# Rework of how the seven-product scheme's right-hand sums are formed: buffer assignment, block loads, and moving the sixth sum from VectorE to accumulating DMAs

A Trainium2 kernel in raw Bass, reviewed for correctness before it was run.

## The reference

~~~python
import jax, jax.numpy as jnp
from jax import lax
import numpy as np
D_MODEL = 1024
BATCH = 1
SEQ = 512
DEPTH = 2
PLE_DIM = 256
EPS = 1e-6
A_GROUPS = 8
A_WIDTH = D_MODEL
CONV_WIDTH = 3
B_GROUPS = 8
B_WIDTH = D_MODEL
B_GDIM = B_WIDTH // B_GROUPS
B_CHUNK = 128
EVEN_IN = 4 * A_WIDTH + 3 * B_WIDTH
EVEN_MIX = A_WIDTH + B_WIDTH
EVEN_SPLITS = [A_WIDTH, 2 * A_WIDTH, 3 * A_WIDTH, 4 * A_WIDTH,
               4 * A_WIDTH + B_WIDTH, 4 * A_WIDTH + 2 * B_WIDTH]
C_HEADS = 8
C_DQK = D_MODEL // C_HEADS
C_DV = 2 * D_MODEL // C_HEADS
C_QK = C_HEADS * C_DQK
C_WIDTH = C_HEADS * C_DV
C_CHUNK = 128
ODD_IN = 2 * C_QK + 3 * C_WIDTH + 2 * C_HEADS
ODD_SPLITS = [C_QK, 2 * C_QK, 2 * C_QK + C_WIDTH, 2 * C_QK + 2 * C_WIDTH, 2 * C_QK + 3 * C_WIDTH]
N_EVEN = (DEPTH + 1) // 2
N_ODD = DEPTH // 2
kernel_name = 'hybrid_conv_gmlp_mlstm_trunk'
def rmsnorm(x, g):
    xf = x.astype(jnp.float32)
    y = xf * lax.rsqrt(jnp.mean(xf * xf, axis=-1, keepdims=True) + EPS)
    return (y * g.astype(jnp.float32)).astype(x.dtype)
def layernorm(x, g, b):
    xf = x.astype(jnp.float32)
    mu = jnp.mean(xf, axis=-1, keepdims=True)
    xc = xf - mu
    y = xc * lax.rsqrt(jnp.mean(xc * xc, axis=-1, keepdims=True) + EPS)
    return (y * g.astype(jnp.float32) + b.astype(jnp.float32)).astype(x.dtype)
def causal_short_conv(z, w):
    seq = z.shape[1]
    zp = jnp.pad(z, ((0, 0), (CONV_WIDTH - 1, 0), (0, 0)))
    out = w[CONV_WIDTH - 1] * z
    for j in range(CONV_WIDTH - 1):
        out = out + w[j] * zp[:, j:j + seq]
    return out
def conv_gmlp_mixer(xn, w_in, conv_w, ln_g, ln_b, w_s, b_s, w_out):
    bsz, seq, _ = xn.shape
    n_chunks = seq // B_CHUNK
    proj = xn @ w_in
    a_b, a_c, a_x, a_gate, b_u, b_v, b_gate = jnp.split(proj, EVEN_SPLITS, axis=-1)
    y_a = a_b * causal_short_conv(a_c * a_x, conv_w) * jax.nn.silu(a_gate)
    v = layernorm(b_v, ln_g, ln_b).reshape(bsz, n_chunks, B_CHUNK, B_GROUPS, B_GDIM)
    causal = jnp.tril(jnp.ones((B_CHUNK, B_CHUNK), dtype=bool))
    w_causal = jnp.where(causal, w_s, jnp.zeros_like(w_s))
    s = jnp.einsum('gts,bnsgc->bntgc', w_causal, v) + b_s[None, None, :, :, None]
    y_b = b_u * s.reshape(bsz, seq, B_WIDTH) * jax.nn.silu(b_gate)
    return jnp.concatenate([y_a, y_b], axis=-1) @ w_out
def mlstm_mixer(xn, w_in, b_if, mh_g, w_out):
    bsz, seq, _ = xn.shape
    nc, L, H = seq // C_CHUNK, C_CHUNK, C_HEADS
    f32 = jnp.float32
    proj = xn @ w_in
    q, k, v, o, z, gif = jnp.split(proj, ODD_SPLITS, axis=-1)
    gif = gif.astype(f32) + b_if.astype(f32)
    i_pre = gif[..., :H].reshape(bsz, nc, L, H)
    log_f = jax.nn.log_sigmoid(gif[..., H:]).reshape(bsz, nc, L, H)
    q = q.astype(f32).reshape(bsz, nc, L, H, C_DQK) * (C_DQK ** -0.5)
    k = k.astype(f32).reshape(bsz, nc, L, H, C_DQK)
    v = v.astype(f32).reshape(bsz, nc, L, H, C_DV)
    b = jnp.cumsum(log_f, axis=2)
    g = b[:, :, -1]
    a = g[:, :, None] - b + i_pre
    def chunk_step(carry, xs):
        c_st, n_st, m_st = carry
        k_c, v_c, a_c, g_c = xs
        m_new = jnp.maximum(g_c + m_st, jnp.max(a_c, axis=1))
        decay = jnp.exp(g_c + m_st - m_new)
        w = jnp.exp(a_c - m_new[:, None])
        c_new = decay[..., None, None] * c_st + jnp.einsum('blh,blhk,blhv->bhkv', w, k_c, v_c)
        n_new = decay[..., None] * n_st + jnp.einsum('blh,blhk->bhk', w, k_c)
        return (c_new, n_new, m_new), (c_st, n_st, m_st)
    init = (jnp.zeros((bsz, H, C_DQK, C_DV), f32), jnp.zeros((bsz, H, C_DQK), f32),
            jnp.zeros((bsz, H), f32))
    xs = (jnp.moveaxis(k, 1, 0), jnp.moveaxis(v, 1, 0), jnp.moveaxis(a, 1, 0), jnp.moveaxis(g, 1, 0))
    _, (c_all, n_all, m_all) = lax.scan(chunk_step, init, xs)
    c_all = jnp.moveaxis(c_all, 0, 1)
    n_all = jnp.moveaxis(n_all, 0, 1)
    m_all = jnp.moveaxis(m_all, 0, 1)
    bt = jnp.moveaxis(b, 3, 2)
    it = jnp.moveaxis(i_pre, 3, 2)
    causal = jnp.tril(jnp.ones((L, L), dtype=bool))
    d = jnp.where(causal, bt[..., :, None] - bt[..., None, :] + it[..., None, :], -jnp.inf)
    m_inter = bt + m_all[..., None]
    m_t = jnp.maximum(m_inter, jnp.max(d, axis=-1))
    p_mat = jnp.exp(d - m_t[..., None]) * jnp.einsum('bnthk,bnshk->bnhts', q, k)
    inter_scale = jnp.exp(m_inter - m_t)
    num = (inter_scale[..., None] * jnp.einsum('bnthk,bnhkv->bnhtv', q, c_all)
           + jnp.einsum('bnhts,bnshv->bnhtv', p_mat, v))
    den = inter_scale * jnp.einsum('bnthk,bnhk->bnht', q, n_all) + jnp.sum(p_mat, axis=-1)
    hc = num / jnp.maximum(jnp.abs(den), jnp.exp(-m_t))[..., None]
    hc = hc * lax.rsqrt(jnp.mean(hc * hc, axis=-1, keepdims=True) + EPS) * mh_g.astype(f32)[:, None, :]
    hc = jnp.moveaxis(hc, 2, 3).reshape(bsz, seq, C_WIDTH).astype(xn.dtype)
    y = hc * jax.nn.sigmoid(o) * jax.nn.silu(z)
    return y @ w_out
def setup_inputs(seed: int = 0) -> dict:
    key = jax.random.key(seed)
    ks = jax.random.split(key, 20)
    def nrm(k, shape, scale):
        return scale * jax.random.normal(k, shape, jnp.float32)
    f_bias = jnp.linspace(3.0, 6.0, C_HEADS, dtype=jnp.float32)
    b_if = jnp.concatenate([nrm(ks[16], (N_ODD, C_HEADS), 0.1),
                            f_bias[None, :] + nrm(ks[17], (N_ODD, C_HEADS), 0.1)], axis=-1)
    return {
        'x': nrm(ks[0], (BATCH, SEQ, D_MODEL), 1.0),
        'p': nrm(ks[1], (DEPTH, BATCH, SEQ, PLE_DIM), 1.0),
        'pre_g': 1.0 + nrm(ks[2], (DEPTH, D_MODEL), 0.02),
        'post_g': 1.0 + nrm(ks[3], (DEPTH, D_MODEL), 0.02),
        'ple_g': 1.0 + nrm(ks[4], (DEPTH, D_MODEL), 0.02),
        'w_ple': nrm(ks[5], (DEPTH, PLE_DIM, D_MODEL), PLE_DIM ** -0.5),
        'w_ple_gate': nrm(ks[6], (DEPTH, D_MODEL, D_MODEL), D_MODEL ** -0.5),
        'even_w_in': nrm(ks[7], (N_EVEN, D_MODEL, EVEN_IN), D_MODEL ** -0.5),
        'even_conv_w': nrm(ks[8], (N_EVEN, CONV_WIDTH, A_WIDTH), CONV_WIDTH ** -0.5),
        'even_ln_g': 1.0 + nrm(ks[9], (N_EVEN, B_WIDTH), 0.02),
        'even_ln_b': nrm(ks[10], (N_EVEN, B_WIDTH), 0.02),
        'even_w_s': nrm(ks[11], (N_EVEN, B_GROUPS, B_CHUNK, B_CHUNK), B_CHUNK ** -0.5),
        'even_b_s': nrm(ks[12], (N_EVEN, B_CHUNK, B_GROUPS), 0.1),
        'even_w_out': nrm(ks[13], (N_EVEN, EVEN_MIX, D_MODEL), EVEN_MIX ** -0.5),
        'odd_w_in': nrm(ks[14], (N_ODD, D_MODEL, ODD_IN), D_MODEL ** -0.5),
        'odd_b_if': b_if,
        'odd_mh_g': 1.0 + nrm(ks[15], (N_ODD, C_HEADS, C_DV), 0.02),
        'odd_w_out': nrm(ks[18], (N_ODD, C_WIDTH, D_MODEL), C_WIDTH ** -0.5),
    }
def reference(x, p, pre_g, post_g, ple_g, w_ple, w_ple_gate, even_w_in, even_conv_w, even_ln_g,
              even_ln_b, even_w_s, even_b_s, even_w_out, odd_w_in, odd_b_if, odd_mh_g, odd_w_out):
    h = x
    for i in range(DEPTH):
        j = i // 2
        xn = rmsnorm(h, pre_g[i])
        if i % 2 == 0:
            y = conv_gmlp_mixer(xn, even_w_in[j], even_conv_w[j], even_ln_g[j], even_ln_b[j],
                                even_w_s[j], even_b_s[j], even_w_out[j])
        else:
            y = mlstm_mixer(xn, odd_w_in[j], odd_b_if[j], odd_mh_g[j], odd_w_out[j])
        h = h + rmsnorm(y, post_g[i])
        gate = jax.nn.sigmoid(rmsnorm(h, ple_g[i]) @ w_ple_gate[i])
        h = h + gate * (p[i] @ w_ple[i])
    return h
_drawn_inputs = setup_inputs
def setup_inputs(seed=0):
    import zlib
    import numpy as np
    out = dict(_drawn_inputs(seed))
    spreads = {}
    factors = {'ple_g': 28.867, 'even_ln_g': 15.351, 'even_ln_b': 15.567, 'odd_mh_g': 26.342}
    for name, (base, spread) in spreads.items():
        noise = np.random.default_rng([zlib.crc32(name.encode()), seed]).standard_normal(out[name].shape)
        drawn = base * np.exp(spread * noise) if base else spread * noise
        out[name] = __import__('jax').numpy.asarray(drawn.astype(out[name].dtype))
    for name, factor in factors.items():
        out[name] = (out[name] * factor).astype(out[name].dtype)
    return out
~~~

## The kernel before

This version passed the check below.

Parts that the change does not touch are left out, as marked.

~~~python
import concourse.bass as bass
from concourse import mybir
F32 = mybir.dt.float32
F32R = mybir.dt.float32r
ACT = mybir.ActivationFunctionType
ALU = mybir.AluOpType
P = 128
SEQ = 512
D = 1024
TILES = SEQ // P
KD = D // P
PLE = 256
WIDE = 2048
HEADS = 8
DV = 256
EPS = 1e-6
SLOT = 2048
NEVER = -1e30
UNITS = 7
ORDER_FIRST = (1, 2, 5, 6, 3, 7, 4)
ORDER = (1, 5, 6, 3, 2, 7, 4)
L_PLACE = {p: k for k, p in enumerate(ORDER)}
RING = 3
ROWS_IN = 4 * UNITS
KIND = "vaaaabb"
STEPS = [(u, p) for u in range(UNITS) for p in (ORDER if u else ORDER_FIRST)]
STEP = {what: g for g, what in enumerate(STEPS)}
LN_AT = {(1, 3): (0,), (1, 4): (1,), (2, 1): (2,), (2, 3): (3,), (3, 1): (4,), (3, 3): (5,), (4, 1): (6,),
         (4, 3): (7,)}
BX, BV, BA, BY, BZ = range(5)
B11, B12, B21, B22 = range(4)
def x_buffer(u):
    return BV if u % 2 else BX
def source(u, p):
    if p in (1, 6, 4):
        return x_buffer(u)
    if p == 7 and u == 0:
        return BV
    return {5: BA, 3: BY, 7: BY, 2: BZ}[p]
S_OUT = [0, 0]
S_PLE = [S_OUT[0] + 8, 0]
S_GATE = [S_PLE[0] + 1, 0]
S_OV0 = S_GATE[0] + 4
S_GIF = S_OV0 + 2
S_QK0 = S_GIF + 1
S_PAIR = S_QK0 + 2
S_OUT[1] = S_PAIR + 3 * 8 + 4
S_PLE[1] = S_OUT[1] + 8
S_GATE[1] = S_PLE[1] + 1
SLOTS = S_GATE[1] + 4
N_OUT = [0, 0]
N_PLE = [N_OUT[0] + 8, 0]
N_GATE = [N_PLE[0] + 8, 0]
N_OV0 = N_GATE[0] + 8
N_GIF = N_OV0 + 4
N_QK0 = N_GIF + 1
N_PAIR = N_QK0 + 4
# ... lines 58 to 60 left out
def slot_ends():
# ... lines 62 to 91 left out
    tail(1)
    return ends
HALF, PRODUCT = range(2)
SLOT_END = slot_ends()
assert len(SLOT_END) == SLOTS
A_PLE = [0, 0]
A_GATE = [8, 0]
A_OV0 = 16
A_QK0 = 20
A_PAIR = 24
A_PLE[1] = A_PAIR + 3 * 12 + 4
A_GATE[1] = A_PLE[1] + 8
V_OUT = [0, 0]
V_GIF = 8
V_PAIR = 9
V_OUT[1] = V_PAIR + 16
def trunk(nc, x, p_in, slots, g_rows, ln_rows, w_mix, b_mix, conv_w, gate_bias, head_g, out):
    base = (nc.sbuf_base + 63) // 64 * 64
    KB = 1024
    def region(at, *spec):
# ... lines 112 to 118 left out
        assert at <= nc.sbuf_usable_end, at
        return made
    W_AT = base
    R_AT = W_AT + 48 * KB
    L_AT = R_AT + 40 * KB
    H_AT = L_AT + 64 * KB
    SCALED_AT = H_AT + 16 * KB
    SQUARE_AT = SCALED_AT + 8 * KB
    Y_AT = SQUARE_AT + 4 * KB
    SMALL_AT = Y_AT + 32 * KB
# ... lines 129 to 176 left out
    def y0_tiles(first, n):
        if first < 14:
            return y0_hi[:, first:first + n], y0_lo[:, first:first + n]
        return y0_hi_end[:, first - 14:first - 14 + n], y0_lo_end[:, first - 14:first - 14 + n]
    tanh_o = g_pre[:, :].rearrange("p (f t) -> p f t", f=2)
    tanh_z = scaled[:, 0].rearrange("p (f t) -> p f t", f=2)
# ... lines 183 to 186 left out
    R_I, R_F, R_T, R_B, R_C, R_M, R_X, R_ONE = range(8)
# ... lines 188 to 190 left out
    SC_C, SC_E, SC_W, SC_D = range(4)
    bank = [nc.alloc_psum_tensor(f"bank{b}", [P, SEQ], F32) for b in range(8)]
# ... lines 193 to 240 left out
    exp_ready = sem("exp_ready")
    kw_ready = sem("kw_ready")
    probs_ready = sem("probs_ready")
    dstate_ready = sem("dstate_ready")
    state_ready = sem("state_ready")
    num_ready = sem("num_ready")
    num_used = sem("num_used")
    msq_ready = sem("msq_ready")
    hc_ready = sem("hc_ready")
    yt_ready = sem("yt_ready")
    x_raw_in = sem("x_raw_in")
    v_raw_in = sem("v_raw_in")
    y_raw_in = sem("y_raw_in")
    z_raw_in = sem("z_raw_in")
    ln_in = sem("ln_in")
    h_in = sem("h_in")
    g_pre_in = sem("g_pre_in")
    s5_sum = sem("s5_sum")
    s6_sum = sem("s6_sum")
    added_in = {5: sem("s5_added_in"), 7: sem("s7_added_in"), 4: sem("s4_added_in")}
    a_in = sem("a_raw_in")
    w7_hi_ready = sem("w7_hi_ready")
    w7_lo_ready = sem("w7_lo_ready")
    prod_done = sem("prod_done")
    first_sum = sem("first_sum")
    first_rstd = sem("first_rstd")
    first_scaled = sem("first_scaled")
    first_xt = sem("first_xt")
    lhs_hi = {p: sem(f"lhs_hi{p}") for p in (1, 2, 4, 5, 6, 3, 7)}
    lhs_lo = {p: sem(f"lhs_lo{p}") for p in (1, 2, 4, 5, 6, 3, 7)}
    full_ready = {p: sem(f"full{p}_ready") for p in (11, 21, 12, 5, 7, 6, 3)}
    b_copied = sem("b_copied")
    s5_copied = sem("s5_copied")
    c_made = sem("c_made")
    s5_made = sem("s5_made")
    a_free = sem("a_free")
    b_free = sem("b_free")
    c_free = sem("c_free")
# ... lines 279 to 303 left out
    def a_of(tp):
        return bank[tp]
    def b_of(tp):
        return bank[2 + tp]
    def c_of(tp):
        return bank[4 + tp]
    def split_done(u, p):
        return 2 * STEP[u, p] + 2
    def s5_used(u, tp):
        return 2 * (u - 1) + tp + 1
    @block.sync
    def _(sp):
# ... lines 316 to 320 left out
        def row(dst, src, done):
            sp.dma_start(dst[:, :], src.to_broadcast([P, D])).then_inc(done, 16)
        def block_in(u, row, b, landed):
            sp.dma_start(raw7[:, b], slots[4 * u + row]).then_inc(landed, 16)
        sp.dma_start(h[:, 0], x[0:P, :]).then_inc(x_in[0], 16)
        row(g_first, g_rows[0:1, :], g_in)
        sp.dma_start(h[:, 1], x[P:2 * P, :]).then_inc(x_in[1], 16)
        block_in(0, B11, BX, x_raw_in)
        for t in range(2, TILES):
            sp.dma_start(h[:, t], x[t * P:(t + 1) * P, :]).then_inc(x_in[t], 16)
        block_in(0, B21, BZ, z_raw_in)
        block_in(0, B12, BV, v_raw_in)
        block_in(0, B22, BY, y_raw_in)
        sp.dma_start(wt[:, :, :], w_mix).then_inc(const_in, 16)
        sp.dma_start(b_tok[:, :], b_mix).then_inc(const_in, 16)
        sp.dma_start(conv_sb[:, :, :], conv_w).then_inc(const_in, 16)
        sp.dma_start(head_g_sb[:, :], head_g).then_inc(const_in, 16)
        sp.dma_start(bias_sb[0:8, :], gate_bias[0:8, :]).then_inc(const_in, 16)
        sp.dma_start(bias_sb[32:40, :], gate_bias[8:16, :]).then_inc(const_in, 16)
        sp.wait_ge(first_scaled, TILES)
        sp.wait_ge(warm, 1)
        row(ln_g, ln_rows[0:1, :], ln_in)
        row(ln_b, ln_rows[1:2, :], ln_in)
        for u in range(UNITS):
            more = u + 1 < UNITS
            if more:
                sp.wait_ge(s6_sum, 2 * u + 2)
                sp.wait_ge(w7_lo_ready, split_done(u, 5))
                block_in(u + 1, B12, BA, a_in)
            if u and more:
                sp.wait_ge(w7_lo_ready, split_done(u - 1, 4))
                block_in(u + 1, B11, x_buffer(u + 1), x_raw_in)
            sp.wait_ge(w7_lo_ready, split_done(u, 2))
            if more:
                block_in(u + 1, B21, BZ, z_raw_in)
            if u == 0:
                sp.wait_ge(w7_lo_ready, split_done(0, 3))
                block_in(1, B22, BY, y_raw_in)
            sp.wait_ge(w7_lo_ready, split_done(u, 7))
            if u == 0:
                block_in(1, B11, x_buffer(1), x_raw_in)
            elif more:
                block_in(u + 1, B22, BY, y_raw_in)
            else:
                load(0, 0, wait=False)
                load(1, 1, wait=False)
        sp.wait_ge(w7_lo_ready, split_done(UNITS - 1, 4))
        def loads(first, last):
            steps = (last - first) // 2
            with sp.Fori(0, steps) as i:
                for r in range(2):
                    load(2 * i + (first + r), (first + r) % 2)
            for s in range(first + 2 * steps, last):
                load(s, s % 2)
        def tail(l):
            sp.dma_start(p_sb[:, :, :], p_in[l].rearrange("(t q) c -> q t c", q=P)).then_inc(tail_in, 16)
            row(g_post, g_rows[3 * l + 1:3 * l + 2, :], tail_in)
            row(g_ple, g_rows[3 * l + 2:3 * l + 3, :], tail_in)
        tail(0)
# ... lines 380 to 396 left out
    def _(pool):
        steps = [0]
        def link(ins):
            ins.then_inc(pool_step, 1)
            steps[0] += 1
            pool.wait_ge(pool_step, steps[0])
        link(pool.memset(ident[:, :], 0.0))
        pool.affine_select(out=ident[:, :], in_=ident[:, :], compare_op=ALU.not_equal, fill=1.0, base=0,
                           pattern=[[-1, P]], channel_multiplier=1).then_inc(ident_ready, 1)
        pool.memset(minus_half[:, :], -0.5).then_inc(const_ready, 1)
        pool.memset(eps_tile[:, :], EPS).then_inc(const_ready, 1)
        pool.wait_ge(const_ready, 2)
        def rstd_of(ready, count, first, second, dst, done):
            pool.wait_ge(ready, count)
            link(pool.tensor_tensor(dst, first, second, ALU.add))
            link(pool.tensor_scalar(dst, dst, 1.0 / D, EPS, ALU.mult, ALU.add))
            pool.tensor_tensor(dst, dst, minus_half[:, 0:1], ALU.pow).then_inc(done, 1)
        def pre(e):
            count = 2 * e + 2 if e // 4 != 1 else 12 + e - 4 + 1
            rstd_of(pre_sum, count, sums[:, 2 * e:2 * e + 1], sums[:, 2 * e + 1:2 * e + 2],
                    rstds[:, e:e + 1], pre_rstd)
        def post(l, t):
            c = 32 + 8 * l + 2 * t
            rstd_of(post_sum, 8 * l + 4 + t + 1, sums[:, c:c + 1], sums[:, c + 1:c + 2],
                    rstds[:, 16 + 4 * l + t:17 + 4 * l + t], post_rstd)
        def add_in(u, row, b, done):
            pool.dma_start(raw7[:, b], slots[4 * u + row], accum_op=ALU.add).then_inc(done, 16)
        def late_sums(u):
            pool.wait_ge(w7_lo_ready, split_done(u, 6))
            add_in(u, B21, x_buffer(u), added_in[4])
            if u == 0:
                pool.wait_ge(s5_sum, 2)
                add_in(0, B22, BV, added_in[7])
            else:
                pool.wait_ge(w7_lo_ready, split_done(u, 3))
                pool.wait_ge(s6_sum, 2 * u + 2)
                add_in(u, B12, BY, added_in[7])
            if u + 1 < UNITS:
                pool.wait_ge(a_in, 16 * (u + 1))
                add_in(u + 1, B11, BA, added_in[5])
        for t in range(TILES):
            c = 24 + 2 * t
            rstd_of(first_sum, 2 * t + 2, sums[:, c:c + 1], sums[:, c + 1:c + 2], rstds[:, 12 + t:13 + t],
                    first_rstd)
        pool.wait_ge(const_in, 16 * 6)
        pool.affine_select(out=wt[:, :, :], in_=wt[:, :, :], compare_op=ALU.is_ge, fill=0.0, base=0,
                           pattern=[[0, 8], [1, P]], channel_multiplier=-1).then_inc(wt_ready, 1)
        late_sums(0)
        for t in range(TILES):
            pool.wait_ge(ln_stats, t + 1)
            link(pool.tensor_scalar(rstds[:, 32 + t:33 + t], bn_mv[:, t, 1:2], 1.0, EPS, ALU.mult, ALU.add))
            pool.tensor_tensor(rstds[:, 32 + t:33 + t], rstds[:, 32 + t:33 + t], minus_half[:, 0:1],
                               ALU.pow).then_inc(ln_rstd, 1)
        for u in range(1, UNITS):
            late_sums(u)
        def tail_norms(l):
            e = 8 * l
            post(l, 0)
# ... lines 455 to 462 left out
        for t in range(TILES):
            pre(4 + t)
        pool.wait_ge(gated_ready, 8)
        link(pool.memset(mask[:, :], 0.0))
        pool.affine_select(out=mask[:, :], in_=mask[:, :], compare_op=ALU.is_ge, fill=NEVER, base=0,
                           pattern=[[1, P]], channel_multiplier=-1).then_inc(wt_ready, 1)
        fixed_steps = steps[0]
        with pool.Fori(0, HEADS // 2) as j:
            for a in range(2):
                pool.wait_ge(msq_ready, 2 * j + (a + 1))
                pool.tensor_tensor(msq[:, a], msq[:, a], eps_tile[:, 0:4], ALU.add).then_inc(pool_step, 1)
                pool.wait_ge(pool_step, 2 * j + (fixed_steps + a + 1))
                pool.tensor_tensor(msq[:, a], msq[:, a], minus_half[:, 0:4], ALU.pow).then_inc(head_rstd, 1)
        steps[0] += HEADS
        tail_norms(1)
    @block.scalar
    def _(act):
        def hi(s, i=0, per_step=0):
            r = s % 2
            act.wait_ge(raw_in[r], 8 * per_step * i + (8 * s + 16 - 8 * r))
            if isinstance(s, int) and s < 2:
                act.wait_ge(prod_done, 2 * (7 * UNITS - 3 + s) + 2)
            else:
                wait_slot_used(act, s - 2, i, per_step)
# ... lines 487 to 497 left out
            last.update(sem=done, n=count[id(done)])
        count = {}
        def x_high(e, t):
            for q in range(2):
                act.wait_ge(xt_ready, 2 * e + q + 1)
                act.activation(x_hi[:, 4 * q:4 * q + 4, t * P:(t + 1) * P],
                               bank[norm_bank(e, t) + q][:, :].rearrange("p (k c) -> p k c", k=4),
                               ACT.Copy).then_inc(xhi_ready, 1)
        def hi7(g):
            u, p = STEPS[g]
            if p == 1:
                act.wait_ge(x_raw_in, 16 * (u + 1))
            if p == 2:
                act.wait_ge(z_raw_in, 16 * (u + 1))
            if p == 3:
                act.wait_ge(y_raw_in, 16 * (u + 1))
            if p == 5 and u:
                act.wait_ge(added_in[5], 16 * u)
            if p in (7, 4):
                act.wait_ge(added_in[p], 16 * (u + 1))
            if g >= RING:
                act.wait_ge(prod_done, 2 * (g - RING) + 2)
            for half in range(2):
                c = slice(half * SLOT // 2, (half + 1) * SLOT // 2)
                if p == 5 and u == 0:
                    act.wait_ge(s5_sum, half + 1)
                if p == 6:
                    act.wait_ge(s6_sum, 2 * u + half + 1)
                act.activation(w7_hi[:, g % RING, c], raw7[:, source(u, p), c], ACT.Copy).then_inc(w7_hi_ready, 1)
        def x_squares(t):
            act.wait_ge(x_in[t], 16)
            for half in range(2):
                c = 24 + 2 * t + half
                square_any(h[:, t, half * SEQ:(half + 1) * SEQ], sums[:, c:c + 1], first_sum)
        def four(q):
            return q[:, :].rearrange("p (k c) -> p k c", k=4)
        def left(t, q, p, full):
            b = bank[(6 if t % 2 == 0 else 4) + q]
            at = slice((t % 2) * P, (t % 2 + 1) * P)
            act.wait_ge(first_xt, 2 * t + q + 1)
            if p:
                act.activation(l_hi[:, L_PLACE[p], :, at], four(b), ACT.Copy).then_inc(lhs_hi[p], 1)
            if full:
                dst = {11: f11, 12: f12, 21: f21}[full]
                act.activation(dst[:, :, at], four(b), ACT.Copy).then_inc(full_ready[full], 1)
        def left_sum(p, src):
# ... lines 544 to 608 left out
        def y_high(tile):
# ... lines 610 to 613 left out
            if tile < 14:
                act.wait_ge(prod_done, 2 * (7 * (UNITS - 1) + tile // 2) + 2)
            else:
                act.wait_ge(s5_free, s5_used(UNITS - 1, 1))
            act.activation(y0_tiles(tile, 1)[0], y32[:, tile:tile + 1], ACT.Copy).then_inc(yhi_ready, 1)
        for k in range(7):
# ... lines 620 to 635 left out
            if k == 0:
                left_sum(7, f21)
        for u in range(1, UNITS):
            was, now = KIND[u - 1], KIND[u]
            for k in range(7):
# ... lines 641 to 664 left out
                if was == "a" and k in (2, 4):
                    conv_copy(2 * (u - 2) + (k - 2) // 2)
                if u == UNITS - 1 and k >= 3:
                    mixed(k - 3)
                if 7 * u + k + 2 < 7 * UNITS:
                    hi7(7 * u + k + 2)
                else:
                    hi(k - 5)
                if u == UNITS - 1 and k >= 1:
                    y_high(2 * k - 2)
                    y_high(2 * k - 1)
        for tp in range(2):
            wide_tanh(UNITS - 1, 4, b_of, tp)
        def tail(l):
            s, n = S_OUT[l], N_OUT[l]
# ... lines 680 to 794 left out
        act.activation(sc[:, SC_D, 0:2].rearrange("p n h -> p (n h)"), bank[7][:, 96:112], ACT.Copy)\
           .then_inc(sc_ready, 1)
        def pair(j, more):
            s = 8 * j + S_PAIR
            def rowscale(a):
# ... lines 800 to 832 left out
            num_copy(1)
            if more:
                hi(S_PAIR + 6, j, 8)
                v_copy(j, N_PAIR + 8, 0, (0, 1))
# ... lines 837 to 850 left out
    def _(dve):
        def lo(s, i=0, per_step=0):
            r = s % 2
            if isinstance(s, int) and s < 2:
                dve.wait_ge(prod_done, 2 * (7 * UNITS - 3 + s) + 2)
            else:
                wait_slot_used(dve, s - 2, i, per_step)
# ... lines 858 to 878 left out
        def x_low(e, t):
            for q in range(2):
                dve.wait_ge(xhi_ready, 2 * e + q + 1)
                at = (slice(None), slice(4 * q, 4 * q + 4), slice(t * P, (t + 1) * P))
                dve.tensor_tensor(x_lo[at], bank[norm_bank(e, t) + q][:, :].rearrange("p (k c) -> p k c", k=4),
                                  x_hi[at].bitcast(F32), ALU.subtract).then_inc(xlo_ready, 1)
        def lo7(g):
            if g >= RING:
                dve.wait_ge(prod_done, 2 * (g - RING) + 2)
            for half in range(2):
                c = slice(half * SLOT // 2, (half + 1) * SLOT // 2)
                dve.wait_ge(w7_hi_ready, 2 * g + half + 1)
                dve.tensor_tensor(w7_lo[:, g % RING, c], raw7[:, source(*STEPS[g]), c],
                                  w7_hi[:, g % RING, c].bitcast(F32), ALU.subtract).then_inc(w7_lo_ready, 1)
        def add(u, p, dst, one, two, done):
            for half in range(2):
                c = slice(half * SLOT // 2, (half + 1) * SLOT // 2)
                dve.tensor_tensor(raw7[:, dst, c], raw7[:, one, c], raw7[:, two, c], ALU.add).then_inc(done, 1)
        def s6_add(u):
            if u:
                dve.wait_ge(added_in[5], 16 * u)
            else:
                dve.wait_ge(s5_sum, 2)
            dve.wait_ge(y_raw_in, 16 * (u + 1))
            dve.wait_ge(w7_lo_ready, split_done(u, 1))
            add(u, 6, x_buffer(u), BA, BY, s6_sum)
        def s5_add():
            dve.wait_ge(x_raw_in, 16)
            dve.wait_ge(v_raw_in, 16)
            add(0, 5, BA, BX, BV, s5_sum)
        def first_norm(t):
            dve.wait_ge(first_rstd, t + 1)
            if t >= 2:
                dve.wait_ge(first_xt, 2 * t - 2)
            dve.scalar_tensor_tensor(scaled[:, t % 2], h[:, t], rstds[:, 12 + t:13 + t], g_first[:, :], ALU.mult,
                                     ALU.mult).then_inc(first_scaled, 1)
        def four(q):
            return q[:, :].rearrange("p (k c) -> p k c", k=4)
        def left(t, q, p):
            b = bank[(6 if t % 2 == 0 else 4) + q]
            at = slice((t % 2) * P, (t % 2 + 1) * P)
            dve.wait_ge(lhs_hi[p], t % 2 + 1)
            if p in (1, 2):
                dve.wait_ge(full_ready[11 if p == 1 else 12], t + 1)
# ... lines 923 to 965 left out
        def ln_apply(n):
# ... lines 967 to 972 left out
            step(dve.scalar_tensor_tensor(v, v, bn_mv[:, t, 0:1], g, ALU.subtract, ALU.mult))
            dve.scalar_tensor_tensor(v, v, rstds[:, 32 + t:33 + t], b, ALU.mult, ALU.add).then_inc(ln_done, 1)
        def z_make(u, src, tp, t, done):
            dve.wait_ge(ac_ready, 4 * (u - 1) + t + 1)
# ... lines 977 to 979 left out
        def g_make(u, src, tp, t, done):
            dve.wait_ge(tanh_ready, 4 * (u - 1) + t + 1)
            if u > 1:
                dve.wait_ge(gt_ready, 2 * (u - 1))
            step(dve.scalar_tensor_tensor(th_a[:, t], th_a[:, t], 1.0, src[:, 0:2 * P], ALU.add, ALU.mult))
            dve.tensor_tensor(g_tok[:, t], th_a[:, t], src[:, 2 * P:4 * P], ALU.mult).then_inc(done, 1)
        def conv(n):
# ... lines 987 to 989 left out
            for tap in (1, 0):
                step(dve.scalar_tensor_tensor(dst, conv_in[:, f, tap:tap + SEQ], conv_sb[:, tap, n:n + 1], dst,
                                              ALU.mult, ALU.add))
            dve.wait_ge(gt_ready, n + 1)
            dve.tensor_tensor(dst, dst, bank[7][:, :], ALU.mult).then_inc(y32_a, 1)
        def wide_silu(u, src, tp, t, done):
            dve.wait_ge(tanh_ready, 4 * (u - 1) + t + 1)
            dve.scalar_tensor_tensor(th_b[:, tp], th_b[:, tp], 1.0, src(tp)[:, :], ALU.add,
                                     ALU.mult).then_inc(done, 1)
        def gu_make(u, src, tp, t, ready, done):
            dve.wait_ge(ready, 2 * u + tp + 1)
            dve.tensor_tensor(gu[:, t], th_b[:, tp], src, ALU.mult).then_inc(done, 1)
        def mix_make(g):
# ... lines 1003 to 1005 left out
            if g % 4 == 0:
                u = UNITS - 2 + g // 4
                dve.wait_ge(c_free, 2 * u + 2)
                dve.wait_ge(s5_free, s5_used(u, 1))
            dve.scalar_tensor_tensor(yb[:, g % 2].rearrange("p (n c) -> p n c", n=TILES), four(bank[6]),
                                     b_tok[:, g:g + 1], gu[:, :, (g % 4) * P:(g % 4 + 1) * P], ALU.add,
                                     ALU.mult).then_inc(yb_ready, 1)
        def y_low(tile):
# ... lines 1014 to 1016 left out
        for k in range(7):
            if k == 0:
                s5_add()
                left_sum(5, f5)
                dve.wait_ge(full_ready[11], 2)
                dve.wait_ge(full_ready[5], 2)
                dve.tensor_tensor(f21[:, :, :], f11[:, :, :], f21[:, :, :], ALU.subtract).then_inc(full_ready[7], 1)
                dve.wait_ge(full_ready[7], 1)
                dve.tensor_tensor(f11[:, :, :], f5[:, :, :], f11[:, :, :], ALU.subtract).then_inc(full_ready[6], 1)
                dve.wait_ge(full_ready[6], 1)
                dve.wait_ge(full_ready[12], 2)
                dve.tensor_tensor(f12[:, :, :], f11[:, :, :], f12[:, :, :], ALU.add).then_inc(full_ready[3], 1)
                left_sum(6, f11)
                left_sum(3, f12)
            if k == 4:
                c_make(0, 1)
            if k == 6:
                s5_make(0, 1)
            lo7(k + 2)
            if k == 0:
                s6_add(0)
                left_sum(7, f21)
            if k == 1:
                dve.wait_ge(const_in, 16 * 6)
                dve.tensor_scalar(conv_sb[:, :, :], conv_sb[:, :, :], 0.5, None, ALU.mult).then_inc(scales_ready, 1)
                dve.wait_ge(scales_ready, 1)
                step(dve.tensor_scalar(head_g_sb[:, :], head_g_sb[:, :], 0.25, None, ALU.mult))
                dve.wait_ge(first_xt, 2 * TILES)
                step(dve.memset(conv_in[:, :, 0:2], 0.0))
            if k == 3:
                c_make(0, 0)
            if k == 4:
                for tp in range(2):
                    stats(0, tp, a_free, tp + 1)
            if k == 5:
                s5_make(0, 0)
            if k == 6:
                s6_add(1)
                for tp in range(2):
                    stats(1, tp, c_free, tp + 1)
        for u in range(1, UNITS):
            was, now = KIND[u - 1], KIND[u]
            for k in range(7):
                g = 7 * u + k
                if k == 3:
                    c_make(u, 1)
                if k == 6:
                    s5_make(u, 1)
                if was == "a" and k == 0:
                    for tp in range(2):
                        z_make(u - 1, b_of, tp, 2 + tp, b_free)
                if g + 2 < 7 * UNITS:
                    lo7(g + 2)
                else:
                    lo(k - 5)
                if k == 0:
# ... lines 1073 to 1086 left out
                    c_make(u, 0)
                if k == 4 and now == "a":
                    for tp in range(2):
                        g_make(u, c_of(tp), tp, tp, c_free)
                if was == "a" and k in (2, 4):
                    conv(2 * (u - 2) + (k - 2) // 2)
                for n in LN_AT.get((u, k), ()):
                    ln_apply(n)
                if u == UNITS - 1 and 2 <= k <= 5:
                    mix_make(k - 2)
                if k == 5:
                    for tp in range(2):
                        if now == "a":
                            z_make(u, a_of, tp, tp, a_free)
                        else:
                            wide_silu(u, a_of, tp, tp, a_free)
                    s5_make(u, 0)
                if k == 6:
                    if u + 1 < UNITS:
                        s6_add(u + 1)
                    for tp in range(2):
                        if now == "b":
                            gu_make(u, c_of(tp)[:, :], tp, tp, a_free, c_free)
                if u == UNITS - 1 and k >= 1:
                    y_low(2 * k - 2)
                    y_low(2 * k - 1)
        for tp in range(2):
            wide_silu(UNITS - 1, b_of, tp, 2 + tp, b_free)
            gu_make(UNITS - 1, s5[:, tp], tp, 2 + tp, b_free, s5_free)
        def split_y(f, tile, src):
            at = bass.ds(tile, 1)
            step(dve.tensor_scalar(y_hi[:, at, :].rearrange("p a t -> p (a t)"), src, 1.0, None, ALU.mult))
            dve.tensor_tensor(y_lo[:, at, :].rearrange("p a t -> p (a t)"), src,
                              y_hi[:, at, :].rearrange("p a t -> p (a t)").bitcast(F32),
                              ALU.subtract).then_inc(y_ready, 1)
        def tail(l):
            s = S_OUT[l]
            for q in range(4):
# ... lines 1125 to 1146 left out
            def residual(t):
# ... lines 1148 to 1153 left out
                dve.wait_ge(dve_freed, V_OUT[l] + 2 * t + 2)
                dve.tensor_tensor(h[:, t], h[:, t], term, ALU.add).then_inc(h_ready, 1)
                dve.wait_ge(h_ready, 4 * l + t + 1)
            term = gated[:, :, :].rearrange("p a c -> p (a c)")
# ... lines 1158 to 1173 left out
            def gate(nb, t):
                k = 8 * l + 4 * nb + t
                c = slice(nb * SEQ, (nb + 1) * SEQ)
                dve.wait_ge(act_freed, A_GATE[l] + 4 * nb + t + 1)
                step(dve.scalar_tensor_tensor(gated[:, k % 2], tanh_g[:, k % 2], 1.0, ple[:, t, c], ALU.add,
                                              ALU.mult))
                dve.scalar_tensor_tensor(h[:, t, c], gated[:, k % 2], 0.5, h[:, t, c], ALU.mult,
                                         ALU.add).then_inc(gated_ready, 1)
                dve.wait_ge(gated_ready, k + 1)
            lo(s + 2)
# ... lines 1184 to 1186 left out
            if l == 1:
                for t in range(TILES):
                    gate(1, t)
                return
            lo(s + 4)
            gate(1, 0)
# ... lines 1193 to 1221 left out
        dve.wait_ge(product_ready, N_GIF + 1)
        step(dve.tensor_scalar(rows[:, R_I], bank[2][0:8, :], bias_sb[0:8, :], None, ALU.add))
        dve.tensor_scalar(rows[:, R_F], bank[2][32:40, :], bias_sb[32:40, :], None, ALU.add)\
           .then_inc(dve_freed, 1)
        dve.wait_ge(dve_freed, V_GIF + 1)
# ... lines 1227 to 1232 left out
        for n in range(TILES):
            step(dve.tensor_tensor_scan(rows[:, R_B, chunk[n]], rows[:, R_ONE, chunk[n]], rows[:, R_F, chunk[n]],
                                        0.0, ALU.mult, ALU.add))
        step(dve.tensor_tensor(rows[:, R_C], rows[:, R_I], rows[:, R_B], ALU.subtract))
        step(dve.memset(m_prev[:, :], 0.0))
        for n in range(TILES):
# ... lines 1239 to 1241 left out
            step(dve.tensor_tensor(m_prev[:, n + 1:n + 2], rows[:, R_M, end:end + 1], rows[:, R_B, end:end + 1],
                                   ALU.add))
            step(dve.tensor_scalar(rows[:, R_X, chunk[n]], rows[:, R_M, chunk[n]], -1.0, m_prev[:, n:n + 1],
                                   ALU.mult, ALU.add))
            step(dve.tensor_scalar(tok_rows[:, SC_C, chunk[n]], rows[:, R_C, chunk[n]], m_prev[:, n:n + 1], None,
                                   ALU.subtract))
# ... lines 1248 to 1268 left out
        dve.wait_ge(wt_ready, 2)
        def pair(j, more):
            def weights(a):
                head = bass.ds(2 * j + a, 1)
# ... lines 1273 to 1278 left out
                for n in range(TILES):
                    ins = dve.scalar_tensor_tensor(expo[:, n * P:(n + 1) * P], bank[4][:, n * P:(n + 1) * P],
                                                   sc[:, SC_C, n, head], mask[:, :], ALU.add, ALU.add)
                    if n < TILES - 1:
                        step(ins)
# ... lines 1284 to 1289 left out
            def states(a):
                for n, b in enumerate(STATE_BANK):
# ... lines 1292 to 1294 left out
                    else:
                        dve.wait_ge(state_ready, 6 * j + (3 * a + n))
                        dve.scalar_tensor_tensor(state[:, n], state[:, n - 1], sc[:, SC_D, n - 1, bass.ds(2 * j + a, 1)],
                                                 bank[b][:, 0:DV + 1], ALU.mult, ALU.add).then_inc(state_ready, 1)
            def z_gate(a):
                for f in range(2):
                    dve.wait_ge(silu_in, 4 * j + (2 * a + f + 1))
                    dve.scalar_tensor_tensor(tanh_z[:, f], tanh_z[:, f], 1.0, bank[2 + f][:, :], ALU.add,
                                             ALU.mult).then_inc(dve_freed, 1)
                    dve.wait_ge(dve_freed, 4 * j + (V_PAIR + 2 * a + f + 1))
                    dve.scalar_tensor_tensor(gates[:, 2 * a + f], tanh_o[:, f], 1.0, tanh_z[:, f], ALU.add,
                                             ALU.mult).then_inc(dve_step, 1)
                    own["n"] += 1
# ... lines 1308 to 1337 left out
            head_norm(1)
            if more:
                head_scale(1)
                mask_row(j + 1, 0)
# ... lines 1342 to 1351 left out
        PAIR_STEPS = 2 * (3 + 1 + 4 + 1 + 2) + 4 * 2
# ... lines 1353 to 1359 left out
    def _(pe):
# ... lines 1361 to 1363 left out
        def feature_tile(s, r, f, b, mine=None):
            w = [t[:, r].rearrange("p (k c) -> p k c", k=KD) for t in (w_hi, w_lo)]
            for k in range(KD):
# ... lines 1367 to 1371 left out
                done = pe.matmul(bank[b][:, :], w[1][:, k, at], x_hi[:, k], start=False, stop=(k == KD - 1))
            return done
        def token_tile(s, r, t, b, left, k0, ks, start, stop, cols=SEQ, at=0):
            w = [q[:, r].rearrange("p (k c) -> p k c", k=ks) for q in (w_hi, w_lo)]
            tt = slice(t * P, (t + 1) * P)
            for k in range(ks):
# ... lines 1378 to 1386 left out
                done = pe.matmul(bank[b][:, :], left_lo, w[0][:, k, c], start=False,
                                 stop=(stop and k == ks - 1))
            return done
        X, Y, PP = (x_hi, x_lo), (y_hi, y_lo), (p_hi, p_lo)
        def transpose_x(e, t):
# ... lines 1392 to 1427 left out
        def product(u, p, tp):
# ... lines 1429 to 1449 left out
            for k in range(4):
                if tp == 0 and k % 2 == 0:
                    pe.wait_ge(w7_lo_ready, 2 * g + k // 2 + 1)
                c = slice(k * SEQ, (k + 1) * SEQ)
                left_hi, left_lo = l_hi[:, L_PLACE[p], k, tt], l_lo[:, L_PLACE[p], k, tt]
# ... lines 1455 to 1504 left out
        first_transpose(3)
        for g in range(1, 7 * UNITS):
            u, p = STEPS[g]
            k = g % 7
            if u and KIND[u - 1] == "a" and k in (2, 4):
                conv_transposes(2 * (u - 2) + (k - 2) // 2)
            if u == UNITS - 1:
                if k >= 3:
                    mix_transposes(k - 3)
# ... lines 1514 to 1517 left out
        def tail(l):
            s = S_OUT[l]
            for nb in range(2):
                for q in range(4):
# ... lines 1522 to 1530 left out
                    for t in range(TILES):
                        if q == 0 and nb == 0 and l == 0:
                            pe.wait_ge(a_free if t < 2 else b_free, 2 * (UNITS - 1) + t % 2 + 1)
                        if q == 0 and nb == 1 and l == 0 and t < 2:
                            pe.wait_ge(c_free, 2 * (UNITS - 1) + t + 1)
                        if q == 0 and nb == 0 and l == 1:
                            if t < 2:
# ... lines 1538 to 1627 left out
        pe.matmul(bank[7][:, 96:112], rows[:, R_ONE, 0:P], diag[:, :, :].rearrange("p n h -> p (n h)"),
                  start=True, stop=True).then_inc(rowst_ready, 1)
        def pair(j, more):
            s = 8 * j + S_PAIR
            def scores(a):
# ... lines 1633 to 1709 left out
PLE_ORDER = [(0, 0), (0, 1), (0, 2), (1, 0), (1, 1), (0, 3), (1, 2), (1, 3)]
STATE_BANK = (7, 6, 4)
NUM_BANK = (5, 7, 6, 4)
# ... lines 1713 to 1768 left out
def kernel(x, p, pre_g, post_g, ple_g, w_ple, w_ple_gate, even_w_in, even_conv_w, even_ln_g, even_ln_b,
# ... lines 1770 to 1788 left out
    args = [nc.dram_tensor(f"in_{n}", a.shape, mybir.dt.from_np(a.dtype), kind="ExternalInput").ap()
            for n, a in arrays.items()]
    out = nc.dram_tensor("out_0", (SEQ, D), F32, kind="ExternalOutput").ap()
# ... lines 1792 to 1795 left out
~~~

## The change

Each unit multiplies by three of its four raw weight blocks and by sums of the blocks. The change keeps the running chain s5, s6, s4 in one buffer, alternating between `BA` and `BV` per unit, and adds each further block with an accumulating DMA from the GpSimd queue. VectorE loses the `s6_add` pass over a whole block, and `BX` is left holding only B11, so the next unit's B11 can be loaded as soon as product 1 has been split.

~~~diff
--- before.py
+++ after.py
@@ -28,16 +28,16 @@
 LN_AT = {(1, 3): (0,), (1, 4): (1,), (2, 1): (2,), (2, 3): (3,), (3, 1): (4,), (3, 3): (5,), (4, 1): (6,),
          (4, 3): (7,)}
 BX, BV, BA, BY, BZ = range(5)
 B11, B12, B21, B22 = range(4)
-def x_buffer(u):
-    return BV if u % 2 else BX
+def sum_buffer(u):
+    return BV if u % 2 else BA
 def source(u, p):
-    if p in (1, 6, 4):
-        return x_buffer(u)
+    if p in (5, 6, 4):
+        return sum_buffer(u)
     if p == 7 and u == 0:
         return BV
-    return {5: BA, 3: BY, 7: BY, 2: BZ}[p]
+    return {1: BX, 3: BY, 7: BY, 2: BZ}[p]
 S_OUT = [0, 0]
 S_PLE = [S_OUT[0] + 8, 0]
 S_GATE = [S_PLE[0] + 1, 0]
 S_OV0 = S_GATE[0] + 4
@@ -255,10 +255,9 @@
     ln_in = sem("ln_in")
     h_in = sem("h_in")
     g_pre_in = sem("g_pre_in")
     s5_sum = sem("s5_sum")
-    s6_sum = sem("s6_sum")
-    added_in = {5: sem("s5_added_in"), 7: sem("s7_added_in"), 4: sem("s4_added_in")}
+    added_in = {5: sem("s5_added_in"), 6: sem("s6_added_in"), 7: sem("s7_added_in"), 4: sem("s4_added_in")}
     a_in = sem("a_raw_in")
     w7_hi_ready = sem("w7_hi_ready")
     w7_lo_ready = sem("w7_lo_ready")
     prod_done = sem("prod_done")
@@ -342,24 +341,25 @@
         row(ln_g, ln_rows[0:1, :], ln_in)
         row(ln_b, ln_rows[1:2, :], ln_in)
         for u in range(UNITS):
             more = u + 1 < UNITS
-            if more:
-                sp.wait_ge(s6_sum, 2 * u + 2)
-                sp.wait_ge(w7_lo_ready, split_done(u, 5))
-                block_in(u + 1, B12, BA, a_in)
             if u and more:
                 sp.wait_ge(w7_lo_ready, split_done(u - 1, 4))
-                block_in(u + 1, B11, x_buffer(u + 1), x_raw_in)
+                block_in(u + 1, B12, sum_buffer(u + 1), a_in)
+            if more:
+                sp.wait_ge(w7_lo_ready, split_done(u, 1))
+                if u == 0:
+                    sp.wait_ge(s5_sum, 2)
+                block_in(u + 1, B11, BX, x_raw_in)
             sp.wait_ge(w7_lo_ready, split_done(u, 2))
             if more:
                 block_in(u + 1, B21, BZ, z_raw_in)
             if u == 0:
                 sp.wait_ge(w7_lo_ready, split_done(0, 3))
                 block_in(1, B22, BY, y_raw_in)
             sp.wait_ge(w7_lo_ready, split_done(u, 7))
             if u == 0:
-                block_in(1, B11, x_buffer(1), x_raw_in)
+                block_in(1, B12, sum_buffer(1), a_in)
             elif more:
                 block_in(u + 1, B22, BY, y_raw_in)
             else:
                 load(0, 0, wait=False)
@@ -421,20 +421,20 @@
                     rstds[:, 16 + 4 * l + t:17 + 4 * l + t], post_rstd)
         def add_in(u, row, b, done):
             pool.dma_start(raw7[:, b], slots[4 * u + row], accum_op=ALU.add).then_inc(done, 16)
         def late_sums(u):
+            pool.wait_ge(w7_lo_ready, split_done(u, 5))
+            add_in(u, B22, sum_buffer(u), added_in[6])
+            if u == 0:
+                add_in(0, B22, BV, added_in[7])
             pool.wait_ge(w7_lo_ready, split_done(u, 6))
-            add_in(u, B21, x_buffer(u), added_in[4])
-            if u == 0:
-                pool.wait_ge(s5_sum, 2)
-                add_in(0, B22, BV, added_in[7])
-            else:
+            add_in(u, B21, sum_buffer(u), added_in[4])
+            if u:
                 pool.wait_ge(w7_lo_ready, split_done(u, 3))
-                pool.wait_ge(s6_sum, 2 * u + 2)
                 add_in(u, B12, BY, added_in[7])
             if u + 1 < UNITS:
                 pool.wait_ge(a_in, 16 * (u + 1))
-                add_in(u + 1, B11, BA, added_in[5])
+                add_in(u + 1, B11, sum_buffer(u + 1), added_in[5])
         for t in range(TILES):
             c = 24 + 2 * t
             rstd_of(first_sum, 2 * t + 2, sums[:, c:c + 1], sums[:, c + 1:c + 2], rstds[:, 12 + t:13 + t],
                     first_rstd)
@@ -512,18 +512,16 @@
             if p == 3:
                 act.wait_ge(y_raw_in, 16 * (u + 1))
             if p == 5 and u:
                 act.wait_ge(added_in[5], 16 * u)
-            if p in (7, 4):
+            if p in (6, 7, 4):
                 act.wait_ge(added_in[p], 16 * (u + 1))
             if g >= RING:
                 act.wait_ge(prod_done, 2 * (g - RING) + 2)
             for half in range(2):
                 c = slice(half * SLOT // 2, (half + 1) * SLOT // 2)
                 if p == 5 and u == 0:
                     act.wait_ge(s5_sum, half + 1)
-                if p == 6:
-                    act.wait_ge(s6_sum, 2 * u + half + 1)
                 act.activation(w7_hi[:, g % RING, c], raw7[:, source(u, p), c], ACT.Copy).then_inc(w7_hi_ready, 1)
         def x_squares(t):
             act.wait_ge(x_in[t], 16)
             for half in range(2):
@@ -893,16 +891,8 @@
         def add(u, p, dst, one, two, done):
             for half in range(2):
                 c = slice(half * SLOT // 2, (half + 1) * SLOT // 2)
                 dve.tensor_tensor(raw7[:, dst, c], raw7[:, one, c], raw7[:, two, c], ALU.add).then_inc(done, 1)
-        def s6_add(u):
-            if u:
-                dve.wait_ge(added_in[5], 16 * u)
-            else:
-                dve.wait_ge(s5_sum, 2)
-            dve.wait_ge(y_raw_in, 16 * (u + 1))
-            dve.wait_ge(w7_lo_ready, split_done(u, 1))
-            add(u, 6, x_buffer(u), BA, BY, s6_sum)
         def s5_add():
             dve.wait_ge(x_raw_in, 16)
             dve.wait_ge(v_raw_in, 16)
             add(0, 5, BA, BX, BV, s5_sum)
@@ -1033,9 +1023,8 @@
             if k == 6:
                 s5_make(0, 1)
             lo7(k + 2)
             if k == 0:
-                s6_add(0)
                 left_sum(7, f21)
             if k == 1:
                 dve.wait_ge(const_in, 16 * 6)
                 dve.tensor_scalar(conv_sb[:, :, :], conv_sb[:, :, :], 0.5, None, ALU.mult).then_inc(scales_ready, 1)
@@ -1050,9 +1039,8 @@
                     stats(0, tp, a_free, tp + 1)
             if k == 5:
                 s5_make(0, 0)
             if k == 6:
-                s6_add(1)
                 for tp in range(2):
                     stats(1, tp, c_free, tp + 1)
         for u in range(1, UNITS):
             was, now = KIND[u - 1], KIND[u]
@@ -1101,10 +1089,8 @@
                         else:
                             wide_silu(u, a_of, tp, tp, a_free)
                     s5_make(u, 0)
                 if k == 6:
-                    if u + 1 < UNITS:
-                        s6_add(u + 1)
                     for tp in range(2):
                         if now == "b":
                             gu_make(u, c_of(tp)[:, :], tp, tp, a_free, c_free)
                 if u == UNITS - 1 and k >= 1:
~~~

## The check

The check is the build for the chip, then a run in the instruction-level simulator with its race detector on. The run must end, and the outputs must be finite and agree with the reference within bounds. The ways it can end:

A. it passes
B. a data race: two accesses to the same memory (SBUF, PSUM or DRAM) that nothing orders, a PSUM bank conflict among them
C. a semaphore race: a wait that different increments can meet, or an increment or clear that is not ordered with a wait and can change what the wait sees
D. deadlock or hang: instructions wait on each other for ever, whether the build finds the cycle, the simulator stops, or the run times out
E. NaN or inf turns up in an output or on the way
F. wrong values: finite, but they differ from the reference by more than the check allows
G. a read of memory that was never written or still holds another tile's data, or an access out of bounds
H. the build refuses the kernel: no space, an operand or instruction that the hardware rules do not allow, or a check of the builder such as low-precision accumulation
I. the chip stops the program with an error

## The review, before the run

**Algebra and buffers.** Unit 0 builds s5 in `BA` on VectorE, then adds B22 for s6 and B21 for s4. Later units load B12, then add B11, B22 and B21. These are the old sums. `source` sends 5, 6 and 4 to `sum_buffer(u)`, 1 to `BX`, and 7 to `BY`, or to `BV` in unit 0.

**Reuse, checked safe.**
- `BX`: reloaded after `split_done(u, 1)`, and in unit 0 also after `s5_sum` 2, since `s5_add` reads it.
- `BV` in unit 0: B22 is added after `split_done(0, 5)`, which implies `s5_sum` 2. It is reloaded after `split_done(0, 7)`.
- `sum_buffer(u + 1)`: reloaded after `split_done(u - 1, 4)`, the last reader two units back.
- `BY`: in unit 0 it is reloaded after `split_done(0, 3)`; in later units B12 is added after `split_done(u, 3)`, and the buffer is reloaded after `split_done(u, 7)`.
- The accumulates into one buffer are separated by a split that waited for the earlier add to land.

**Counts.** `added_in[6]`, `[7]` and `[4]` each rise 16 per unit and are awaited at `16 * (u + 1)`. `added_in[5]` starts with unit 1 and is awaited at `16 * u`. `x_raw_in`, `y_raw_in` and `z_raw_in` are observed before the next load on the same semaphore.

**`a_in`, doubtful.** SP issues unit 1's B12 after `split_done(0, 7)` = 12. It issues unit 2's B12 after `split_done(0, 4)` = 14. Neither split depends on GpSimd's `pool.wait_ge(a_in, 16)`, so two DMAs can be in flight on one semaphore with an intermediate wait. The Trainium skill's DMA page warns that such a wait can be met by a mixture of both transfers' increments. The old code was ordered here through `s6_sum`. A detector that does not treat one queue as FIFO could object.

**GpSimd program order, the place of least trust.** The stream is `late_sums(0)`, then four trips of `pool.wait_ge(ln_stats, t + 1)`, then `late_sums(1)` onwards. In the old version the first consumers of `late_sums(1)` were steps 12 and 13 (products 7 and 4). Step 9 (unit 1, product 6) waited on `s6_sum`, which VectorE supplied at the end of unit 0. Now step 9 needs `late_sums(1)`.

Unit 1 proceeds as follows:
1. `ORDER` is (1, 5, 6, ...), so g = 9 is product 6. ScalarE reaches `hi7(9)` at u = 1, k = 0 and waits for `added_in[6]` ≥ 32.
2. The second 16 comes from `add_in(1, B22, ...)` in `late_sums(1)`, behind the layernorm loop, which needs `ln_stats` 4.
3. VectorE's unit-0 loop calls `stats` only on tokens 0 and 1 (`stats(0, tp, a_free, ...)` and `stats(1, tp, c_free, ...)`). Tokens 2 and 3 come from the `b` banks and `s5`. `b` is complete only after product 4, the last step of unit 0.
4. No `stats` call stands between the end of unit 0 and `lo7(9)`. The only earlier consumer in the unit loop is guarded by `was == "a"`, and unit 0 is "v". The remaining statistics must therefore be in the omitted code after `lo7(9)`.
5. `lo7(9)` waits for `w7_hi_ready` ≥ 19, which `hi7(9)` must raise.

So GpSimd waits for VectorE's token-2 statistics. VectorE waits for ScalarE's high half of step 9. ScalarE waits for GpSimd's B22 add. None can move. PE then runs out of split weights, and SP stops at a later `w7_lo_ready` wait.

Unit 0 does not have this problem, because `late_sums(0)` precedes the layernorm loop. Later units have no foreign wait between calls. The step-9 cycle does not depend on timing.

**Other.** There are no new shapes, dtypes, PSUM accesses or SBUF regions. The accumulating DMA form was already used and passed. Summation order changes only trivially.

The main uncertainty is whether the simulator reports the `a_in` overlap before the stall, since both B12 loads are issued earlier.

A 4%, B 3%, C 23%, D 66%, E 1%, F 1%, G 1%, H 1%, I 0%

Forecast: D

## The result

The version failed with a semaphore race.

~~~text
SemaphoreRace: Pool (I-361) waits for semaphore $173 a_raw_in >= 16, which can be met by SP (I-163) (incremented it to 16) and also by SP (I-165) (incremented it to 32): on hardware the wait may pass after either.
~~~

## The repair

A later version passed the same check. Against the failing version:

~~~diff
--- before.py
+++ after.py
@@ -251,19 +251,19 @@
     x_raw_in = sem("x_raw_in")
     v_raw_in = sem("v_raw_in")
     y_raw_in = sem("y_raw_in")
     z_raw_in = sem("z_raw_in")
     ln_in = sem("ln_in")
     h_in = sem("h_in")
     g_pre_in = sem("g_pre_in")
     s5_sum = sem("s5_sum")
     added_in = {5: sem("s5_added_in"), 6: sem("s6_added_in"), 7: sem("s7_added_in"), 4: sem("s4_added_in")}
-    a_in = sem("a_raw_in")
+    a_in = [sem("a_raw_in0"), sem("a_raw_in1")]
     w7_hi_ready = sem("w7_hi_ready")
     w7_lo_ready = sem("w7_lo_ready")
     prod_done = sem("prod_done")
     first_sum = sem("first_sum")
     first_rstd = sem("first_rstd")
     first_scaled = sem("first_scaled")
     first_xt = sem("first_xt")
     lhs_hi = {p: sem(f"lhs_hi{p}") for p in (1, 2, 4, 5, 6, 3, 7)}
     lhs_lo = {p: sem(f"lhs_lo{p}") for p in (1, 2, 4, 5, 6, 3, 7)}
@@ -338,33 +338,33 @@
         sp.dma_start(bias_sb[32:40, :], gate_bias[8:16, :]).then_inc(const_in, 16)
         sp.wait_ge(first_scaled, TILES)
         sp.wait_ge(warm, 1)
         row(ln_g, ln_rows[0:1, :], ln_in)
         row(ln_b, ln_rows[1:2, :], ln_in)
         for u in range(UNITS):
             more = u + 1 < UNITS
             if u and more:
                 sp.wait_ge(w7_lo_ready, split_done(u - 1, 4))
-                block_in(u + 1, B12, sum_buffer(u + 1), a_in)
+                block_in(u + 1, B12, sum_buffer(u + 1), a_in[u % 2])
             if more:
                 sp.wait_ge(w7_lo_ready, split_done(u, 1))
                 if u == 0:
                     sp.wait_ge(s5_sum, 2)
                 block_in(u + 1, B11, BX, x_raw_in)
             sp.wait_ge(w7_lo_ready, split_done(u, 2))
             if more:
                 block_in(u + 1, B21, BZ, z_raw_in)
             if u == 0:
                 sp.wait_ge(w7_lo_ready, split_done(0, 3))
                 block_in(1, B22, BY, y_raw_in)
             sp.wait_ge(w7_lo_ready, split_done(u, 7))
             if u == 0:
-                block_in(1, B12, sum_buffer(1), a_in)
+                block_in(1, B12, sum_buffer(1), a_in[0])
             elif more:
                 block_in(u + 1, B22, BY, y_raw_in)
             else:
                 load(0, 0, wait=False)
                 load(1, 1, wait=False)
         sp.wait_ge(w7_lo_ready, split_done(UNITS - 1, 4))
         def loads(first, last):
             steps = (last - first) // 2
             with sp.Fori(0, steps) as i:
@@ -426,34 +426,35 @@
             add_in(u, B22, sum_buffer(u), added_in[6])
             if u == 0:
                 add_in(0, B22, BV, added_in[7])
             pool.wait_ge(w7_lo_ready, split_done(u, 6))
             add_in(u, B21, sum_buffer(u), added_in[4])
             if u:
                 pool.wait_ge(w7_lo_ready, split_done(u, 3))
                 add_in(u, B12, BY, added_in[7])
             if u + 1 < UNITS:
-                pool.wait_ge(a_in, 16 * (u + 1))
+                pool.wait_ge(a_in[u % 2], 16 * (u // 2 + 1))
                 add_in(u + 1, B11, sum_buffer(u + 1), added_in[5])
         for t in range(TILES):
             c = 24 + 2 * t
             rstd_of(first_sum, 2 * t + 2, sums[:, c:c + 1], sums[:, c + 1:c + 2], rstds[:, 12 + t:13 + t],
                     first_rstd)
         pool.wait_ge(const_in, 16 * 6)
         pool.affine_select(out=wt[:, :, :], in_=wt[:, :, :], compare_op=ALU.is_ge, fill=0.0, base=0,
                            pattern=[[0, 8], [1, P]], channel_multiplier=-1).then_inc(wt_ready, 1)
         late_sums(0)
+        late_sums(1)
         for t in range(TILES):
             pool.wait_ge(ln_stats, t + 1)
             link(pool.tensor_scalar(rstds[:, 32 + t:33 + t], bn_mv[:, t, 1:2], 1.0, EPS, ALU.mult, ALU.add))
             pool.tensor_tensor(rstds[:, 32 + t:33 + t], rstds[:, 32 + t:33 + t], minus_half[:, 0:1],
                                ALU.pow).then_inc(ln_rstd, 1)
-        for u in range(1, UNITS):
+        for u in range(2, UNITS):
             late_sums(u)
         def tail_norms(l):
             e = 8 * l
             post(l, 0)
             post(l, 1)
             pre(e)
             post(l, 2)
             pre(e + 1)
             post(l, 3)
~~~

## Which parts matter

Each of these was run through the same check:

- only the part of the repair at lines 445 to 445 (from `for t in range(TILES):`) of the failing version: failed with a semaphore race, as before
- only the part of the repair at lines 450 to 450 (from `for u in range(1, UNITS):`) of the failing version: failed with a semaphore race, as before
- the repair without its part at lines 445 to 445 (from `for t in range(TILES):`) of the failing version: deadlocked ("DeadlockException: Deadlock detected! / simulate(): machine quiescent with 23 timeline(s) still parked — deadlock: /   core 0 I-169: parked on SemWait { wait: SyncWait { sync_type: semaphore, id: 176, ant_name: Some("w7_lo_ready"), wait_mode: sem_ge_imm, wait_value: Some(24), wait_reg: None }, receive_overhead_ns: 0 }")
- the repair without its part at lines 450 to 450 (from `for u in range(1, UNITS):`) of the failing version: failed with a data race ("RaceCondition: Single-core race (core 0) / READ(raw7_75) without proper synchronization with prior op WRITE(raw7_75) that updates s6_added_in to 48, but this READ only waited on s6_added_in >= 32. Both are SDMA packets (numbered per (queue, engine) ring, over the whole run, in the order their producers registered them): prior is packets on SWDGE queue 0 (qPoolDynamic) engines 0,1,2,3,4,5,6,7,8,9,10,11,12,13,14,15 (#8 on engine 0); current is packets on SWDGE queue 0 (qPoolDynamic) engines 0,1,2,3,4,5,6,7,8,9,10,11,12,13,14,15 (#9 on engine 0): same ring ")

## Why

**The fault.** One semaphore, `a_in`, counts the B12 load of every unit after unit 0. SP issues the next load without knowing that GpSimd has passed its wait for the previous one.

Order of events in the failing version:

1. At the end of trip u = 0, SP waits for `split_done(0, 7)`. Product 7 is step 5 of `ORDER_FIRST`, so the value is 12. SP then runs `block_in(1, B12, sum_buffer(1), a_in)`, which takes the semaphore to 16.
2. At the start of trip u = 1, SP waits for `split_done(u - 1, 4)`. Product 4 is step 6, so the value is 14. SP then runs `block_in(u + 1, B12, sum_buffer(u + 1), a_in)`, which takes the semaphore to 32.
3. GpSimd, at the end of `late_sums(0)`, runs `pool.wait_ge(a_in, 16 * (u + 1))`, that is ≥ 16.

Step 6 needs `added_in[4]`. GpSimd issues that add before its `a_in` wait, so 14 splits say nothing about whether the wait has passed. What GpSimd signals after the wait is `added_in[5]`, first awaited at step 8. Both increments can therefore meet the wait, which is what the tool says.

The pattern recurs on later trips: the load for unit u + 1 is released by product 4 of unit u - 1, while the wait for unit u's load stands at the end of `late_sums(u - 1)`.

The old code had the missing edge twice. SP waited for `s6_sum` at `2 * u + 2` and for `split_done(u, 5)` before each B12 load on `a_in`. For u ≥ 1, both `s6_add(u)` and `hi7` of product 5 waited for `added_in[5]` at `16 * u`, which follows the GpSimd wait. The change removed `s6_sum` and also moved the load ahead of product 5 of unit u, so both edges went, and the moved load gained no substitute.

**What removes it.** The `a_in` lines: two semaphores, chosen by `u % 2`, with the wait `16 * (u // 2 + 1)`. The loads of units 1 and 2 no longer share a counter. The next load on the same semaphore, at trip u, is unit u + 1's after unit u - 1's. SP issues it after product 4 of unit u - 1, which follows product 5 of that unit. Product 5 needed the `added_in[5]` that GpSimd raised after waiting for unit u - 1's B12. The reuse is ordered, so this is a cure and does not merely silence the check.

The runs agree. Either other part alone still gives the semaphore race. The repair without either of them fails differently. The `a_in` lines alone were not run.

**The other two lines.** They move `late_sums(1)` ahead of the layernorm loop, and they belong together.

- Without line 445's part, `late_sums(1)` never runs. `added_in[6]` stays at 16, `hi7(9)` needs 32, and splits stop at 18. A wait for `w7_lo_ready` 24, which is `split_done(1, 2)`, is never met.
- Without line 450's part, `late_sums(1)` runs twice. B22 is added again and the semaphore rises to 48, hence the data race.

Neither line touches the semaphore race.

**Not settled.** No run keeps `late_sums(1)` behind the layernorm loop with the `a_in` fault cured. Whether that order deadlocks, as the review argued, is not run. The printed deadlock comes from a version that lacks the call altogether, so it does not test the point. Part of the VectorE code that would decide it is left out.

## On a chip

It could do harm: the Trainium skill's DMA page says that when two in-flight DMAs share a semaphore, early engine completions of the second can fill the count before the first has landed. GpSimd's accumulate of B11 could then read bytes that B12 has not yet reached, or be overwritten by them, and s5, s6 and s4 of that unit would be wrong. Whether the two loads overlap in time on a chip is not shown.

## The review in hindsight

The review named the cause and chose another letter. Its `a_in` paragraph has both loads, the values 12 and 14, the missing dependence on the GpSimd wait, and the lost `s6_sum` order.

It then played the finding down with "A detector that does not treat one queue as FIFO could object", and closed on "The main uncertainty is whether the simulator reports the `a_in` overlap before the stall", though it added that both B12 loads are issued earlier. Its own numbers pointed to the semaphore race as the first failure. The second load needs 14 splits, while the suspected stall is at step 9, with 18 splits already done. SP can therefore issue the load before any such stall.

The argument for the deadlock was neither confirmed nor refuted. The printed deadlock belongs to a version without `late_sums(1)`. The argument also rested on where VectorE gathers the remaining statistics, which is partly in lines left out, so 66% was more than it had earned as the first failure.

## What to carry to other kernels

When a change deletes a semaphore or moves an instruction ahead of a wait, list every order that the semaphore or wait carried, including orders between third parties: here `s6_sum` and the wait for `split_done(u, 5)` each also kept SP's next load behind GpSimd's wait on the last one. For each DMA semaphore with intermediate waits, find what makes the issuer of increment n + 1 come after the waiter on n, or after increment n itself has landed; if nothing does, add such an order, or use one semaphore per in-flight slot and check that reuse of each is ordered. When two faults are suspected, compare the counts at which each arises to say which comes first.
